# A change to a kernel

A Trainium2 kernel in Tile. Each change is traced through the code before it is run; then its result is given, and at the end why.

## The inputs

From the reference program:

~~~python
D_MODEL = 1024
BATCH = 1
SEQ = 256
DEPTH = 1
HEAD_DIM = 64
MOBA_HEADS = 8
MOBA_WIDTH = MOBA_HEADS * HEAD_DIM
MOBA_BLOCK = 256
MOBA_TOPK = 3
MOBA_Q_CHUNK = 16
DIFF_HEADS = 4
DIFF_QK_DIM = HEAD_DIM
DIFF_V_DIM = 2 * HEAD_DIM
DIFF_WIDTH = DIFF_HEADS * DIFF_V_DIM
MIX_WIDTH = MOBA_WIDTH + DIFF_WIDTH
IN_SPLITS = (MOBA_WIDTH, MOBA_WIDTH, MOBA_WIDTH,
             DIFF_HEADS * 2 * DIFF_QK_DIM, DIFF_HEADS * 2 * DIFF_QK_DIM, DIFF_WIDTH)
IN_COLS = sum(IN_SPLITS)
ATTN_Q_BLOCK = 128
ROPE_THETA = 10000.0
EPS = 1e-6
NEG_INF = -1e30
PEER_HEADS = 8
PEER_NKEYS = 128
PEER_EXPERTS = PEER_NKEYS * PEER_NKEYS
PEER_DK = 256
PEER_HALF = PEER_DK // 2
PEER_TOPK = 16
PEER_TOK_CHUNK = 128
kernel_name = "hymba_moba_diffattn_peer_layer"
_drawn_inputs = setup_inputs
def setup_inputs(seed: int = 0) -> dict:
    key = jax.random.key(seed)
    ks = jax.random.split(key, 20)
    f32 = jnp.float32
    def nrm(k, shape, scale):
        return jax.random.normal(k, shape, f32) * scale
    def gain(k, shape):
        return 1.0 + 0.01 * jax.random.normal(k, shape, f32)
    L = DEPTH
    return {
        "x": jax.random.normal(ks[0], (BATCH, SEQ, D_MODEL), f32),
        "attn_norm": gain(ks[1], (L, D_MODEL)),
        "w_in": nrm(ks[2], (L, D_MODEL, IN_COLS), D_MODEL ** -0.5),
        "q_norm_moba": gain(ks[3], (L, HEAD_DIM)),
        "k_norm_moba": gain(ks[4], (L, HEAD_DIM)),
        "q_norm_diff": gain(ks[5], (L, 2, DIFF_QK_DIM)),
        "k_norm_diff": gain(ks[6], (L, 2, DIFF_QK_DIM)),
        "lambda_q1": nrm(ks[7], (L, DIFF_QK_DIM), 0.1),
        "lambda_k1": nrm(ks[8], (L, DIFF_QK_DIM), 0.1),
        "lambda_q2": nrm(ks[9], (L, DIFF_QK_DIM), 0.1),
        "lambda_k2": nrm(ks[10], (L, DIFF_QK_DIM), 0.1),
        "moba_out_gain": gain(ks[11], (L, MOBA_HEADS, HEAD_DIM)),
        "diff_out_gain": gain(ks[12], (L, DIFF_HEADS, DIFF_V_DIM)),
        "w_out": nrm(ks[13], (L, MIX_WIDTH, D_MODEL), MIX_WIDTH ** -0.5),
        "ffn_norm": gain(ks[14], (L, D_MODEL)),
        "peer_query": nrm(ks[15], (L, D_MODEL, PEER_HEADS * PEER_DK), D_MODEL ** -0.5),
        "peer_sub_keys": nrm(ks[16], (L, PEER_HEADS, 2, PEER_NKEYS, PEER_HALF), PEER_HALF ** -0.5),
        "peer_down": nrm(ks[17], (L, PEER_EXPERTS, D_MODEL), D_MODEL ** -0.5),
        "peer_up": nrm(ks[18], (L, PEER_EXPERTS, D_MODEL), (PEER_HEADS * PEER_TOPK) ** -0.5),
    }
def setup_inputs(seed=0):
    import zlib
    import numpy as np
    out = dict(_drawn_inputs(seed))
    spreads = {}
    factors = {'attn_norm': 4.422,
     'q_norm_moba': 8.0,
     'k_norm_moba': 8.0,
     'q_norm_diff': 8.0,
     'k_norm_diff': 8.0,
     'lambda_k1': 29.152,
     'lambda_q2': 26.11,
     'lambda_k2': 38.515,
     'moba_out_gain': 50.525,
     'diff_out_gain': 64.0,
     'ffn_norm': 64.0,
     'lambda_q1': 8.0}
    for name, (base, spread) in spreads.items():
        noise = np.random.default_rng([zlib.crc32(name.encode()), seed]).standard_normal(out[name].shape)
        drawn = base * np.exp(spread * noise) if base else spread * noise
        out[name] = __import__('jax').numpy.asarray(drawn.astype(out[name].dtype))
    for name, factor in factors.items():
        out[name] = (out[name] * factor).astype(out[name].dtype)
    return out
~~~

## The kernel

This version passes the check below.

~~~python
import math
from contextlib import ExitStack
import numpy as np
import concourse.bass as bass
import concourse.tile as tile
from concourse import mybir
from concourse._compat import with_exitstack
FT = mybir.dt.float32
BF = mybir.dt.bfloat16
FR = mybir.dt.float32r
I32 = mybir.dt.int32
U32 = mybir.dt.uint32
AF = mybir.ActivationFunctionType
OP = mybir.AluOpType
AX = mybir.AxisListType
PSUM = bass.MemoryType.PSUM
P = 128
T = 256
NT = 2
D = 1024
KC = D // P
HD = 64
EPS = 1e-6
NKEY = 128
TOPK = 16
PH = 8
NSEL = PH * TOPK
NEG = -1e30
LAM0 = 0.8 - 0.6 * math.exp(-0.3 * 0)
PAIRS = [(a, b) for a in range(TOPK) for b in range(TOPK) if (a + 1) * (b + 1) <= TOPK]
NCAND = len(PAIRS)
RUNS = ((0, 1, 0, 8), (1, 1, 0, 4), (2, 1, 0, 2), (3, 1, 0, 2), (4, 4, 0, 1),
        (0, 1, 8, 8), (1, 1, 4, 4), (2, 1, 2, 3), (3, 1, 2, 2), (4, 1, 1, 2), (5, 3, 1, 1), (8, 8, 0, 1))
NHALF = 20
SEGS = ((0, 1, 16), (1, 1, 8), (2, 1, 5), (3, 1, 4), (4, 1, 3), (5, 1, 2), (6, 1, 2), (7, 1, 2), (8, 8, 1))
GT = 84
ST = T - GT
T0D = P - GT
RING = 2
RING2 = 2
RING3 = 1
TRING = 7
WRING = 4
HRING = 5
H_R, H_L = ((0, 1, 2), (3, 2, 3), (0, 1, 2), (3, 2, 3), (0, 1, 2), (3, 2, 3), (3, 3, 3)), 4
JA = sum(map(sum, H_R)) + H_L
assert JA % 2 == 0
N_ACT = 2
LO_G = (1,)
OH = 2
H_O = (2,)
U_END = 4
LAST = 1
UB = 3
PRE = 4
S_R = ((1, 1, 2),) * 7
SPL = 2
ACC_V = 0
W_G = 0
TAIL = 3
ACC_H = 0
U_Q = 2.0
@with_exitstack
def hymba_peer_kernel(ctx, tc, xT_d, x_d, an_d, fn_d, fnT_d, win_d, qkg_d, lam_d, og_d, wout_d,
                      wq_d, sk_d, uv_d, dn_d, rope_d, iop_d, outa_d, outb_d):
    nc = tc.nc
    V, S, G, PE = nc.vector, nc.scalar, nc.gpsimd, nc.tensor
    left, right = ExitStack(), ExitStack()
    const = ctx.enter_context(tc.tile_pool(name="const", bufs=1))
    small = ctx.enter_context(tc.tile_pool(name="small", bufs=3))
    psS = ExitStack()
    psA = psS.enter_context(tc.tile_pool(name="psA", bufs=4, space=PSUM))
    psP = ExitStack()
    psB = psP.enter_context(tc.tile_pool(name="psB", bufs=4, space=PSUM))
    gat = ctx.enter_context(tc.tile_pool(name="gat", bufs=RING, side="right"))
    x1p = right.enter_context(tc.tile_pool(name="x1p", bufs=1, side="right"))
    att = right.enter_context(tc.tile_pool(name="att", bufs=1, side="right"))
    aw = right.enter_context(tc.tile_pool(name="aw", bufs=2, side="right"))
    wts = right.enter_context(tc.tile_pool(name="wts", bufs=WRING, side="right"))
    whp = right.enter_context(tc.tile_pool(name="whp", bufs=HRING, side="right"))
    pj = ExitStack()
    pa = pj.enter_context(tc.tile_pool(name="pa", bufs=1, side="right"))
    pw = pj.enter_context(tc.tile_pool(name="pw", bufs=2, side="right"))
    qop = pj.enter_context(tc.tile_pool(name="qop", bufs=4, side="right"))
    def bcast(dst, src, n):
        nc.sync.dma_start(dst, bass.AP(tensor=src.tensor, offset=src.offset, ap=[[0, P], [1, n]]))
    def fetch(key, src, quarters=range(4)):
        raw[key] = []
        for q in quarters:
            w = wts.tile([P, 2, 512], FT, name="w")
            nc.sync.dma_start(w, src[:, 2 * q:2 * q + 2])
            raw[key].append(w.rearrange("p k n -> p (k n)"))
    def high(key):
        W[key] = []
        for w in raw[key]:
            h = whp.tile([P, 2, 512], FR, name="wh")
            S.copy(h.rearrange("p k n -> p (k n)"), w)
            W[key].append(h)
    def low(key):
        for i, w in enumerate(raw.pop(key)):
            h = W[key][i]
            l = whp.tile([P, 2, 512], FR, name="wl")
            (G if i in LO_G else V).tensor_tensor(l.rearrange("p k n -> p (k n)"), w, h.rearrange("p k n -> p (k n)").bitcast(FT),
                            op=OP.subtract)
            W[key][i] = h, l
    def split(key, src, quarters=range(4)):
        fetch(key, src, quarters)
        high(key)
        low(key)
    def ps():
        return psA.tile([P, 512], FT, name="psA")
    xT = [aw.tile([P, KC, P], FT, name=f"xT{t}", tag="ex") for t in range(NT)]
    x2 = [(x1p if t else const).tile([P, D], FT, name=f"x{t}") for t in range(NT)]
    an = pa.tile([P, KC], FT, name="an")
    nc.sync.dma_start(xT[0][:, :4], xT_d[0][:, :4])
    nc.scalar.dma_start(an, an_d)
    fnT = const.tile([P, KC], FT, name="fnT")
    rope = pa.tile([P, NT, 2, HD], FT, name="rope")
    qkg = pa.tile([P, 2, 6, HD], FT, name="qkg")
    lamt = pa.tile([P, 4, HD], FT, name="lamt")
    og = att.tile([P, D], FT, name="og")
    ij = pa.tile([P, P], I32, name="ij")
    G.iota(ij, pattern=[[1, P]], base=0, channel_multiplier=-1)
    ident = const.tile([P, P], FT, name="ident")
    V.tensor_scalar(ident, ij, 0.0, None, op0=OP.is_equal)
    identb = att.tile([P, P], BF, name="identb")
    V.tensor_scalar(identb, ij, 0.0, None, op0=OP.is_equal)
    maskb = att.tile([P, P], BF, name="maskb")
    V.tensor_scalar(maskb, ij, 0.0, NEG, op0=OP.is_gt, op1=OP.mult)
    iota = const.tile([P, NKEY], FT, name="iota")
    G.iota(iota, pattern=[[1, NKEY]], base=0, channel_multiplier=0, allow_small_or_imprecise_dtypes=True)
    def rsqrt(dst, ssq, n, mean):
        v = small.tile([P, n], FT, name="rs_v")
        a = small.tile([P, n], FT, name="rs_a")
        b = small.tile([P, n], FT, name="rs_b")
        V.tensor_scalar(v, ssq, 1.0 / mean, EPS, op0=OP.mult, op1=OP.add)
        V.tensor_scalar(dst.bitcast(I32), v.bitcast(I32), 1, None, op0=OP.arith_shift_right)
        V.tensor_scalar(dst.bitcast(I32), dst.bitcast(I32), -1, 0x5F3759DF, op0=OP.mult, op1=OP.add)
        V.tensor_tensor(a, dst, v, op=OP.mult)
        V.tensor_tensor(a, a, dst, op=OP.mult)
        V.tensor_scalar(b, a, 0.375, -1.25, op0=OP.mult, op1=OP.add)
        V.tensor_tensor(a, a, b, op=OP.mult)
        V.scalar_tensor_tensor(dst, a, 1.875, dst, op0=OP.add, op1=OP.mult)
        V.tensor_tensor(a, dst, v, op=OP.mult)
        V.scalar_tensor_tensor(a, a, -0.5, dst, op0=OP.mult, op1=OP.mult)
        V.scalar_tensor_tensor(dst, a, 1.5, dst, op0=OP.add, op1=OP.mult)
    def bc(t, n):
        return t[:, :, None].to_broadcast([P, t.shape[1], n])
    r1t = att.tile([P, NT], FT, name="r1")
    r1 = [r1t[:, t:t + 1] for t in range(NT)]
    xs, raw = {}, {}
    def gain_x(tt, c):
        V.tensor_tensor(xT[tt][:, c], xT[tt][:, c], an[:, c, None].to_broadcast([P, 4, P]), op=OP.mult)
    def norm_in():
        ss = small.tile([P, NT], FT, name="ss1")
        for tt in range(NT):
            junk = att.tile([P, D], FT, name="junk", tag="pT")
            S.activation(junk, x2[tt], AF.Square, accum_out=ss[:, tt:tt + 1])
        rsqrt(r1t, ss, NT, D)
    def split_x(tt):
        h = pa.tile([P, KC, P], FR, name=f"xh{tt}")
        l = pa.tile([P, KC, P], FR, name=f"xl{tt}")
        for c in (slice(0, 4), slice(4, 8)):
            gain_x(tt, c)
            S.copy(h[:, c], xT[tt][:, c])
            V.tensor_tensor(l[:, c], xT[tt][:, c], h[:, c].bitcast(FT), op=OP.subtract)
        xs[tt] = h, l
    ropeC, ropeS = [], []
    def tables():
        for tt in range(NT):
            c = pa.tile([P, 6, HD], FT, name=f"rC{tt}")
            s = pa.tile([P, 6, HD], FT, name=f"rS{tt}")
            G.tensor_tensor(c, qkg[:, 0], rope[:, tt, 0, None, :].to_broadcast([P, 6, HD]), op=OP.mult)
            G.tensor_tensor(s, qkg[:, 1], rope[:, tt, 1, None, :].to_broadcast([P, 6, HD]), op=OP.mult)
            ropeC.append(c)
            ropeS.append(s)
    nlam = att.tile([P, 1], FT, name="nlam")
    def lambdas():
        le = pa.tile([P, 2], FT, name="le")
        lj = pa.tile([P, HD], FT, name="lj")
        for m in range(2):
            V.scalar_tensor_tensor(lj, lamt[:, 2 * m], 1.0, lamt[:, 2 * m + 1], op0=OP.mult, op1=OP.mult,
                                   accum_out=le[:, m:m + 1])
        S.activation(le, le, AF.Exp)
        V.tensor_tensor(nlam, le[:, 1:2], le[:, 0:1], op=OP.subtract)
        V.tensor_scalar(nlam, nlam, -LAM0, None, op0=OP.add)
        V.tensor_scalar(og[:, 512:], og[:, 512:], 1.0 - LAM0, None, op0=OP.mult)
    scale = HD ** -0.5
    DIFF, MOBA = 0, 1
    GRP = {0: (2, 2), 1: (4, 2), 2: (0, 1), 3: (1, 1)}
    W, qk, vals, pend, soft, outs, mixT = {}, {}, {}, {}, {}, {}, {}
    pps = {}
    def proj(ci):
        for tt in range(NT):
            pps[ci, tt] = psB.tile([P, 512], FT, name="psB")
        for q in range(4):
            wh, wl = W[ci][q]
            for tt in range(NT):
                xh, xl = xs[tt]
                for k in range(2):
                    kk = 2 * q + k
                    p = pps[ci, tt]
                    PE.matmul(p, lhsT=xh[:, kk], rhs=wh[:, k], start=(kk == 0), stop=False)
                    PE.matmul(p, lhsT=xl[:, kk], rhs=wh[:, k], start=False, stop=False)
                    PE.matmul(p, lhsT=xh[:, kk], rhs=wl[:, k], start=False, stop=(kk == KC - 1))
    def evac(ci, tt):
        p = pps.pop((ci, tt))
        if ci >= 4:
            v = att.tile([P, 512], FT, name=f"v{ci}_{tt}")
            S.activation(v, p, AF.Copy, scale=r1[tt])
            vals[ci - 4, tt] = v
            return
        pr = pw.tile([P, 8, HD], FT, name="pr")
        S.activation(pr.rearrange("p h d -> p (h d)"), p, AF.Copy, scale=r1[tt])
        sq = aw.tile([P, 8, HD], FT, name="sq")
        S.activation(sq.rearrange("p h d -> p (h d)"), p, AF.Square, scale=r1[tt])
        ss = small.tile([P, 8], FT, name="ssq")
        V.tensor_reduce(ss, sq, axis=AX.X, op=OP.add)
        rs = small.tile([P, 8], FT, name="rsq")
        rsqrt(rs, ss, 8, HD)
        g0, n = GRP[ci]
        nh = 8 // n
        o = qop.tile([P, 8, HD], FT, name="qo")
        t = pa.tile([P, 8, HD], FT, name="qt", tag="qt")
        prv, ov, tv = (a.rearrange("p (h m) d -> p h m d", m=n) for a in (pr, o, t))
        for m in range(n):
            for hf in range(2):
                a = slice(hf * 32, hf * 32 + 32)
                b = slice(32 - hf * 32, 64 - hf * 32)
                G.tensor_tensor(tv[:, :, m, a], prv[:, :, m, b],
                                ropeS[tt][:, None, g0 + m, a].to_broadcast([P, nh, 32]), op=OP.mult)
            V.tensor_tensor(ov[:, :, m], prv[:, :, m],
                            ropeC[tt][:, None, g0 + m, :].to_broadcast([P, nh, HD]), op=OP.mult)
        G.tensor_tensor(o, o, t, op=OP.add)
        V.tensor_tensor(o, o, bc(rs, HD), op=OP.mult)
        pend[ci, tt] = o
    def turn(ci, tt):
        of = pend.pop((ci, tt)).rearrange("p h d -> p (h d)")
        pt = ps().rearrange("p (a b) -> p a b", b=P)
        for b in range(4):
            PE.transpose(pt[:, b], of[:, b * P:(b + 1) * P], ident)
        q = att.tile([P, 4, P], FT, name=f"qk{ci}_{tt}" if ci % 2 else f"qk{ci}")
        S.copy(q, pt)
        qk[ci, tt] = q
    def scores(tt, grp):
        cq = 2 * grp
        qT = qk[cq, tt]
        nk = (tt + 1) * P
        hb = 512 // nk
        ex = aw.tile([P, 8, nk], FT, name="ex")
        mx = small.tile([P, 8], FT, name="mx")
        z = small.tile([P, 8], FT, name="z")
        for b0 in range(0, 8, 2 * hb):
            pss = [ps().rearrange("p (a b) -> p a b", b=nk) for _ in range(2)]
            for j in range(hb):
                for par in range(2):
                    hd = b0 + 2 * j + par
                    p = pss[par]
                    rows = slice(64 * par, 64 * par + 64)
                    if tt:
                        PE.matmul(p[:, j, :P], lhsT=qT[rows, hd // 2], rhs=qk[cq + 1, 0][rows, hd // 2],
                                  start=True, stop=True)
                    PE.matmul(p[:, j, tt * P:], lhsT=identb, rhs=maskb, start=True, stop=False)
                    PE.matmul(p[:, j, tt * P:], lhsT=qT[rows, hd // 2], rhs=qk[cq + 1, tt][rows, hd // 2],
                              start=False, stop=True)
            for par in range(2):
                m = mx[:, b0 + par:b0 + 2 * hb:2]
                V.tensor_reduce(m, pss[par], axis=AX.X, op=OP.max)
                V.tensor_scalar(m, m, -scale, None, op0=OP.mult)
                for j in range(hb):
                    hd = b0 + 2 * j + par
                    S.activation(ex[:, hd], pss[par][:, j], AF.Exp, scale=scale, bias=mx[:, hd:hd + 1],
                                 accum_out=z[:, hd:hd + 1])
        rz = small.tile([P, 8], FT, name="rz")
        V.reciprocal(rz, z)
        if grp == DIFF:
            cf = small.tile([P, 4], FT, name="cf")
            rzv = rz.rearrange("p (h m) -> p h m", m=2)
            V.tensor_scalar(cf, rzv[:, :, 1], nlam, None, op0=OP.mult)
            for h in range(4):
                V.tensor_scalar(ex[:, 2 * h], ex[:, 2 * h], rz[:, 2 * h:2 * h + 1], None, op0=OP.mult)
                V.scalar_tensor_tensor(ex[:, 2 * h], ex[:, 2 * h + 1], cf[:, h:h + 1], ex[:, 2 * h],
                                       op0=OP.mult, op1=OP.add)
        soft[tt, grp] = ex, rz
    def probsT(tt, grp):
        ex, rz = soft.pop((tt, grp))
        nm, step = (4, 2) if grp == DIFF else (8, 1)
        nb = tt + 1
        blocks = [(h, kb) for h in range(nm) for kb in range(nb)]
        pT = att.tile([P, nm * nb, P], FT, name="pT", tag="pT")
        for i0 in range(0, len(blocks), 4):
            pt = ps().rearrange("p (a b) -> p a b", b=P)
            for j, (h, kb) in enumerate(blocks[i0:i0 + 4]):
                PE.transpose(pt[:, j], ex[:, h * step, kb * P:(kb + 1) * P], ident)
            S.copy(pT[:, i0:i0 + 4], pt)
        soft[tt, grp] = pT, rz
    def attend(tt, grp):
        pT, rz = soft.pop((tt, grp))
        nm, dv = (4, 128) if grp == DIFF else (8, 64)
        nb = tt + 1
        po = ps().rearrange("p (a b) -> p a b", b=dv)
        for h in range(nm):
            for kb in range(nb):
                PE.matmul(po[:, h], lhsT=pT[:, h * nb + kb],
                          rhs=vals[grp, kb][:, h * dv:(h + 1) * dv], start=(kb == 0), stop=(kb == nb - 1))
        o = aw.tile([P, nm, dv], FT, name="ao")
        sq = aw.tile([P, nm, dv], FT, name="sq")
        ss = small.tile([P, nm], FT, name="ssq")
        rs = small.tile([P, nm], FT, name="rsq")
        if grp == DIFF:
            S.copy(o, po)
            V.tensor_scalar(sq, o, 2.0 ** 67, -2.0 ** 67, op0=OP.min, op1=OP.max)
            S.activation(sq, sq, AF.Square, scale=2.0 ** -8)
            V.tensor_reduce(ss, sq, axis=AX.X, op=OP.add)
            fin = small.tile([P, nm], FT, name="fin")
            V.tensor_scalar(fin, ss, 2.0 ** 112, None, op0=OP.is_lt)
            V.tensor_scalar(ss, ss, 2.0 ** 112, None, op0=OP.min)
            rsqrt(rs, ss, nm, dv * 2.0 ** -16)
            V.tensor_tensor(rs, rs, fin, op=OP.mult)
        else:
            V.tensor_tensor(o, po, bc(rz, dv), op=OP.mult)
            S.activation(sq, o, AF.Square)
            V.tensor_reduce(ss, sq, axis=AX.X, op=OP.add)
            rsqrt(rs, ss, nm, dv)
        c0 = 512 * (1 - grp)
        V.tensor_tensor(o, o, bc(rs, dv), op=OP.mult)
        of = o.rearrange("p h d -> p (h d)")
        V.tensor_tensor(of, of, og[:, c0:c0 + 512], op=OP.mult)
        outs[tt, grp] = of
    def mixturn(tt, grp):
        of = outs.pop((tt, grp))
        pt = ps().rearrange("p (a b) -> p a b", b=P)
        for b in range(4):
            PE.transpose(pt[:, b], of[:, b * P:(b + 1) * P], ident)
        mh = aw.tile([P, 4, P], FR, name="mh")
        ml = aw.tile([P, 4, P], FR, name="ml")
        S.copy(mh, pt)
        V.tensor_tensor(ml, pt, mh.bitcast(FT), op=OP.subtract)
        mixT[tt, grp] = mh, ml
    wops = {}
    def wout(tt, grp):
        mh, ml = mixT.pop((tt, grp))
        for n in range(2):
            if grp == MOBA:
                wops[tt, n] = psB.tile([P, 512], FT, name="psB") if 2 * tt + n < 4 else ps()
            for i in range(4):
                wh, wl = W["o", n, 1 - grp][i // 2]
                w = wops[tt, n]
                PE.matmul(w, lhsT=mh[:, i], rhs=wh[:, i % 2], start=(grp == MOBA and i == 0), stop=False)
                PE.matmul(w, lhsT=ml[:, i], rhs=wh[:, i % 2], start=False, stop=False)
                PE.matmul(w, lhsT=mh[:, i], rhs=wl[:, i % 2], start=False, stop=(grp == DIFF and i == 3))
    xn, xgT, r2 = {}, {}, {}
    xnTd = const.tile([P, KC, ST], FT, name="xnTd", tag="xnTd")
    x2T = const.tile([P, KC, ST], FT, name="x2T")
    def resid(tt):
        for n in range(2):
            c = slice(n * 512, (n + 1) * 512)
            V.tensor_tensor(x2[tt][:, c], wops.pop((tt, n)), x2[tt][:, c], op=OP.add)
        xgT[tt] = rt1.tile([P, KC, P], FT, name=f"xgT{tt}")
        for c0 in range(0, KC, 4):
            pt = ps().rearrange("p (a b) -> p a b", b=P)
            for b in range(4):
                PE.transpose(pt[:, b], x2[tt][:, (c0 + b) * P:(c0 + b + 1) * P], ident)
            V.tensor_tensor(xgT[tt][:, c0:c0 + 4], pt, fnT[:, c0:c0 + 4, None].to_broadcast([P, 4, P]), op=OP.mult)
            if tt:
                S.copy(x2T[:, c0:c0 + 4, :P], pt)
            else:
                S.copy(x2T[:, c0:c0 + 4, P:], pt[:, :, GT:])
    def norm(tt):
        junk = aw.tile([P, D], FT, name="junk", tag="ex")
        ss = small.tile([P, 1], FT, name="ss1")
        S.activation(junk, x2[tt], AF.Square, accum_out=ss)
        r2[tt] = const.tile([P, 1], FT, name=f"r2_{tt}")
        rsqrt(r2[tt], ss, 1, D)
        xn[tt] = const.tile([P, D], FT, name="xn0") if tt == 0 else aw.tile([P, D], FT, name="xn1", tag="ex")
        V.scalar_tensor_tensor(xn[tt], x2[tt], r2[tt], fn, op0=OP.mult, op1=OP.mult)
    def turnx(tt):
        for c0 in range(0, KC, 4):
            pt = ps().rearrange("p (a b) -> p a b", b=P)
            for b in range(4):
                PE.transpose(pt[:, b], xn[tt][:, (c0 + b) * P:(c0 + b + 1) * P], ident)
            if tt:
                S.copy(xnTd[:, c0:c0 + 4, :P], pt)
            else:
                S.copy(xnTd[:, c0:c0 + 4, P:], pt[:, :, GT:])
    A, B = 0, 1
    fetch(2, win_d[2], (0,))
    nc.sync.dma_start(xT[0][:, 4:], xT_d[0][:, 4:])
    nc.sync.dma_start(xT[1], xT_d[1])
    split_x(A)
    high(2)
    low(2)
    first = W[2]
    split(2, win_d[2], (1, 2, 3))
    W[2] = first + W[2]
    split_x(B)
    nc.scalar.dma_start(rope, rope_d)
    nc.sync.dma_start(x2[0], x_d[0:P])
    nc.sync.dma_start(x2[1], x_d[P:])
    norm_in()
    split(5, win_d[5])
    bcast(qkg, qkg_d, 2 * 6 * HD)
    tables()
    proj(2)
    evac(2, A)
    evac(2, B)
    bcast(lamt, lam_d, 4 * HD)
    bcast(og, og_d, D)
    nc.sync.dma_start(fnT, fnT_d)
    split(3, win_d[3])
    proj(5)
    evac(5, A)
    evac(5, B)
    lambdas()
    split(0, win_d[0])
    turn(2, A)
    proj(3)
    evac(3, A)
    evac(3, B)
    split(4, win_d[4])
    turn(3, A)
    scores(A, MOBA)
    proj(0)
    evac(0, A)
    evac(0, B)
    turn(2, B)
    turn(3, B)
    scores(B, MOBA)
    split(1, win_d[1])
    probsT(A, MOBA)
    proj(4)
    evac(4, A)
    evac(4, B)
    turn(0, A)
    attend(A, MOBA)
    for n in range(2):
        split(("o", n, 0), wout_d[n], (0, 1))
    probsT(B, MOBA)
    proj(1)
    evac(1, A)
    evac(1, B)
    attend(B, MOBA)
    mixturn(A, MOBA)
    turn(1, A)
    scores(A, DIFF)
    turn(0, B)
    turn(1, B)
    scores(B, DIFF)
    mixturn(B, MOBA)
    probsT(A, DIFF)
    pj.close()
    rt1 = left.enter_context(tc.tile_pool(name="rt1", bufs=1))
    rt = left.enter_context(tc.tile_pool(name="rt", bufs=2))
    scp = left.enter_context(tc.tile_pool(name="scp", bufs=3))
    fn = rt1.tile([P, D], FT, name="fn", tag="s2")
    bcast(fn, fn_d, D)
    wout(A, MOBA)
    attend(A, DIFF)
    probsT(B, DIFF)
    wout(B, MOBA)
    attend(B, DIFF)
    for n in range(2):
        split(("o", n, 1), wout_d[n], (2, 3))
    mixturn(A, DIFF)
    wout(A, DIFF)
    resid(A)
    norm(A)
    mixturn(B, DIFF)
    wout(B, DIFF)
    resid(B)
    norm(B)
    iop = rt1.tile([P, NCAND], FT, name="iop")
    bcast(iop, iop_d, NCAND)
    sk = rt1.tile([P, 2 * PH, NKEY], FT, name="sk")
    nc.scalar.dma_start(sk, sk_d)
    eid = const.tile([P, NSEL], I32, name="eid")
    gate = [const.tile([P, NSEL], FT, name=f"gate{t}") for t in range(NT)]
    ef = [const.tile([P, NSEL], FT, name=f"ef{t}") for t in range(NT)]
    qs, scs, rs1 = {}, {}, {}
    def load_q(c4, pool, tag):
        W["q", c4] = []
        for i in range(4):
            W["q", c4].append(pool.tile([P, 2, 512], FT, name="wq", tag=tag))
            nc.sync.dma_start(W["q", c4][i], wq_d[c4][:, 2 * i:2 * i + 2])
    def query(tt, c4):
        w = W["q", c4]
        q = rt.tile([P, 4, P], FT, name="qs")
        p = ps().rearrange("p (a b) -> p a b", b=P)
        for c in range(4):
            for k in range(KC):
                PE.matmul(p[:, c], lhsT=w[k // 2][:, k % 2, c * P:(c + 1) * P], rhs=xgT[tt][:, k],
                          start=(k == 0), stop=(k == KC - 1))
        S.copy(q, p)
        qs[tt, c4] = q
    def keys(tt, c4):
        sc = scp.tile([P, 4, NKEY], FT, name="sc")
        p = ps().rearrange("p (a b) -> p a b", b=NKEY)
        q = qs.pop((tt, c4))
        for c in range(4):
            PE.matmul(p[:, c], lhsT=q[:, c], rhs=sk[:, c4 * 4 + c], start=True, stop=True)
        S.activation(sc.rearrange("p a b -> p (a b)"), p.rearrange("p a b -> p (a b)"), AF.Copy, scale=r2[tt])
        scs[tt, c4] = sc
    def sums(eng, dst, src, runs):
        o = 0
        for a0, na, b0, nb in runs:
            d = dst[:, :, o:o + na * nb]
            if na == 1:
                eng.tensor_tensor(d, src[:, :, 1, b0:b0 + nb], src[:, :, 0, a0:a0 + 1].to_broadcast([P, 2, nb]), op=OP.add)
            else:
                eng.tensor_tensor(d, src[:, :, 0, a0:a0 + na], src[:, :, 1, b0:b0 + 1].to_broadcast([P, 2, na]), op=OP.add)
            o += na * nb
    def route1(tt, c4):
        sc = scs.pop((tt, c4))
        ts_ = rt1.tile([P, 2, 2, TOPK], FT, name="tops", tag="tops")
        ti = rt1.tile([P, 2, 2, TOPK], U32, name="topi", tag="topi")
        s2 = rt1.tile([P, 4, NKEY], FT, name="s2", tag="s2")
        hm = [(ts_[:, n // 2, n % 2], ti[:, n // 2, n % 2], sc[:, n], s2[:, n]) for n in range(4)]
        for t, i, a, b in hm:
            V.max(t[:, :8], a)
        for t, i, a, b in hm:
            V.max_index(i[:, :8], t[:, :8], a)
        for t, i, a, b in hm:
            V.match_replace(b, t[:, :8], a, -3.0e38)
        for t, i, a, b in hm:
            V.max(t[:, 8:], b)
        for t, i, a, b in hm:
            V.max_index(i[:, 8:], t[:, 8:], b)
        tf = rt.tile([P, 2, 2, TOPK], FT, name="tf")
        V.tensor_copy(tf, ti)
        V.tensor_scalar(tf[:, :, 0], tf[:, :, 0], float(NKEY), None, op0=OP.mult)
        cs = rt1.tile([P, 2, NCAND], FT, name="cs", tag="cs")
        ci = rt.tile([P, 2, NCAND], FT, name="ci")
        sums(G, ci, tf, RUNS)
        sums(V, cs, ts_, [(a0, na, 0, nb) for a0, na, nb in SEGS])
        yield
        best = rt1.tile([P, 2, TOPK], FT, name="best", tag="best")
        pos = rt1.tile([P, 2, TOPK], U32, name="pos", tag="pos")
        s3 = rt1.tile([P, 2, NCAND], FT, name="s3", tag="s3")
        for h in range(2):
            V.max(best[:, h, :8], cs[:, h])
        for h in range(2):
            V.max_index(pos[:, h, :8], best[:, h, :8], cs[:, h])
        for h in range(2):
            V.match_replace(s3[:, h], best[:, h, :8], cs[:, h], -3.0e38)
        for h in range(2):
            V.max(best[:, h, 8:], s3[:, h])
        for h in range(2):
            V.max_index(pos[:, h, 8:], best[:, h, 8:], s3[:, h])
        posf = rt1.tile([P, 2, TOPK], FT, name="posf", tag="posf")
        V.tensor_copy(posf, pos)
        hits = []
        for k0, n in ((0, NHALF), (8, NCAND)):
            e = rt.tile([P, 2, 8, n], FT, name=f"hit{k0}")
            V.tensor_tensor(e, iop[:, None, None, :n].to_broadcast([P, 2, 8, n]),
                            posf[:, :, k0:k0 + 8, None].to_broadcast([P, 2, 8, n]), op=OP.is_equal)
            for h in range(2):
                G.tensor_tensor(e[:, h], e[:, h], ci[:, h, None, :n].to_broadcast([P, 8, n]), op=OP.mult)
            hits.append(e)
        c0 = c4 * 2 * TOPK
        g = gate[tt][:, c0:c0 + 2 * TOPK].rearrange("p (h k) -> p h k", h=2)
        V.tensor_tensor(g, best, best[:, :, 0:1].to_broadcast([P, 2, TOPK]), op=OP.subtract)
        S.activation(g, g, AF.Exp)
        rs1[tt, c4] = hits, g
        yield
    def route2(tt, c4):
        hits, g = rs1.pop((tt, c4))
        c0 = c4 * 2 * TOPK
        fv = ef[tt][:, c0:c0 + 2 * TOPK].rearrange("p (h k) -> p h k", h=2)
        for i, e in enumerate(hits):
            V.tensor_reduce(fv[:, :, 8 * i:8 * i + 8], e, axis=AX.X, op=OP.add)
        if tt == 0:
            V.tensor_copy(eid[:, c0:c0 + 2 * TOPK], ef[tt][:, c0:c0 + 2 * TOPK])
        gz = small.tile([P, 2], FT, name="gz")
        V.tensor_reduce(gz, g, axis=AX.X, op=OP.add)
        V.reciprocal(gz, gz)
        V.tensor_tensor(g, g, bc(gz, TOPK), op=OP.mult)
    rows, dots, pool = {}, {}, {}
    rings, made = [gat] * RING, [0]
    def issue():
        while made[0] < NSEL and rings:
            k = made[0]
            made[0] += 1
            pool[k] = rings.pop(0)
            rows[k] = pool[k].tile([P, 2 * D], FT, name="uv")
            G.indirect_dma_start(out=rows[k][:GT], out_offset=None, in_=uv_d,
                                 in_offset=bass.IndirectOffsetOnAxis(ap=eid[:GT, k:k + 1], axis=0))
    def finish(k):
        uv, h = rows.pop(k), dots.pop(k)
        S.activation(h, h, AF.Gelu)
        S.activation(h, h, AF.Copy, scale=gate[0][:GT, k:k + 1])
        if k % 4 < (ACC_V if ng[0] == ST else ACC_H if halves[1:] else 0):
            V.scalar_tensor_tensor(x2[0][:GT], uv[:GT, D:], h, x2[0][:GT], op0=OP.mult, op1=OP.add)
        else:
            S.activation(uv[:GT, D:], uv[:GT, D:], AF.Copy, scale=h)
            G.tensor_tensor(x2[0][:GT], x2[0][:GT], uv[:GT, D:], op=OP.add)
        rings.append(pool.pop(k))
        issue()
    def slots():
        issue()
        for k in range(NSEL):
            h = small.tile([P, 1], FT, name="hdot")[:GT]
            V.scalar_tensor_tensor(rows[k][:GT, :D], rows[k][:GT, :D], 1.0, xn[0][:GT], op0=OP.mult, op1=OP.mult,
                                   accum_out=h)
            dots[k] = h
            if k:
                finish(k - 1)
            yield k
        finish(NSEL - 1)
        yield NSEL
    slot = slots()
    done = [0]
    def gather(n):
        for _ in range(min(n, NSEL + 1 - done[0])):
            next(slot)
            done[0] += 1
    halves, nh, ng, nu = [], [0], [0], [0]
    def weight(j, n=1):
        return halves[0][:, j:j + n] if j < JA else halves[1][:, j - JA:j - JA + n]
    def hidden(n):
        for _ in range(n):
            j, g = nh[0], ng[0]
            if j >= JA * len(halves) and j < JA or j >= NKEY or j >= JA and len(halves) < 2:
                return
            nh[0] += 1
            nu[0] += 1
            w = tabs[0].tile([P, KC, P], FT, name="dn", tag="tab")
            nc.sync.dma_start(w, dn_d[j])
            p = ps()
            for k in range(KC):
                PE.matmul(p[:, :ST], lhsT=w[:, k], rhs=xnTd[:, k], start=(k == 0), stop=(k == KC - 1))
            wt = weight(j)[:, 0]
            if g:
                h = tabs[1].tile([P, ST], FT, name="h")
                S.activation(h[:, :g], p[:, :g], AF.Gelu)
            if g < ST:
                S.activation(wt[:, g:], p[:, g:ST], AF.Gelu)
            if g:
                V.tensor_tensor(wt[:, :g], h[:, :g], wt[:, :g], op=OP.mult)
    tabs = []
    load_q(0, wts, "w")
    query(0, 0)
    keys(0, 0)
    turnx(B)
    turnx(A)
    list(route1(0, 0))
    query(1, 0)
    route2(0, 0)
    gather(1)
    right.close()
    psP.close()
    tabs += [ctx.enter_context(tc.tile_pool(name=n, bufs=b, side="right"))
             for n, b in (("tab", TRING), ("hp", 3))]
    wa = ctx.enter_context(tc.tile_pool(name="wa", bufs=1, side="right"))
    halves.append(wa.tile([P, JA, ST], FT, name="wa"))
    lst = ctx.enter_context(tc.tile_pool(name="lst", bufs=1, side="right"))
    gat2 = ctx.enter_context(tc.tile_pool(name="gat2", bufs=RING2, side="right"))
    rings += [gat2] * RING2
    ctx.enter_context(left)
    lists = {}
    def turnlist(tt):
        t0 = 0 if tt else GT
        n = P - t0
        lt = lst.tile([P, 3, n], FT, name=f"lt{tt}")
        ei = lst.tile([P, n], I32, name="ei")
        li = lt.bitcast(I32)
        p = ps().rearrange("p (a b) -> p a b", b=P)
        PE.transpose(p[:, 0], ef[tt], ident)
        PE.transpose(p[:, 1], gate[tt], ident)
        V.tensor_copy(ei, p[:, 0, t0:])
        S.copy(lt[:, 2], p[:, 1, t0:])
        V.tensor_scalar(li[:, 0], ei, 7, None, op0=OP.arith_shift_right)
        V.tensor_scalar(li[:, 1], ei, 127, None, op0=OP.bitwise_and)
        V.tensor_copy(lt[:, :2], li[:, :2])
        lists[tt] = lt
    ctx.enter_context(tc.manual_schedule())
    order = [(1, 0), (0, 1), (1, 1), (0, 2), (1, 2), (0, 3), (1, 3)]
    load_q(1, tabs[0], "tab")
    keys(1, 0)
    for n, o in enumerate(order):
        r = route1(*o)
        c4 = o[1] + 1
        if o[0] and c4 < 4:
            query(0, c4)
            query(1, c4)
        next(r)
        gather(S_R[n][0])
        if o[0] and c4 < 4:
            keys(0, c4)
            keys(1, c4)
        hidden(H_R[n][0])
        next(r)
        gather(S_R[n][1])
        hidden(H_R[n][1])
        if n:
            route2(*order[n - 1])
        gather(S_R[n][2])
        hidden(H_R[n][2])
        if not o[0] and c4 < 4:
            load_q(c4, tabs[0], "tab")
    turnlist(0)
    hidden(H_L)
    route2(*order[-1])
    turnlist(1)
    left.close()
    gp = ctx.enter_context(tc.tile_pool(name="gp", bufs=1))
    halves.append(gp.tile([P, NKEY - JA, ST], FT, name="wb"))
    rings += [ctx.enter_context(tc.tile_pool(name="gat3", bufs=RING3))] * RING3
    ohs = ExitStack()
    oh = ohs.enter_context(tc.tile_pool(name="oh", bufs=OH))
    cols = [(1, t) for t in range(P)] + [(0, t) for t in range(T0D)]
    def onehots(q):
        ab = oh.tile([P, 2, 4, NKEY], FT, name="oab")
        l, t0 = cols[q]
        for m, n in ((1, N_ACT), (0, 4)):
            V.tensor_tensor(ab[:, m, :n], iota[:, None, :].to_broadcast([P, n, NKEY]),
                            lists[l][:, m, t0:t0 + n, None].to_broadcast([P, n, NKEY]), op=OP.is_equal)
        for i in range(N_ACT):
            S.activation(ab[:, 1, i], ab[:, 1, i], AF.Copy, scale=lists[l][:, 2, t0 + i:t0 + i + 1])
        for i in range(N_ACT, 4):
            V.tensor_scalar(ab[:, 1, i], iota, lists[l][:, 1, t0 + i:t0 + i + 1], lists[l][:, 2, t0 + i:t0 + i + 1],
                            op0=OP.is_equal, op1=OP.mult)
        return ab[:, 0], ab[:, 1]
    nu[0], u0, s0 = 0, nh[0], done[0]
    def pace():
        gather(max(0, s0 + int(nu[0] * (NSEL + 1 - s0) / (2 * NKEY - u0 + U_Q * ST / 4 - U_END)) - done[0]))
    ahead = [onehots(q) for q in range(0, 4 * OH, 4)]
    for q in range(0, ST, 4):
        a, b = ahead.pop(0)
        p = ps().rearrange("p (a b) -> p a b", b=NKEY)
        for i in range(4):
            PE.matmul(p[:, i], lhsT=a[:, i], rhs=b[:, i], start=True, stop=True)
        if q + 4 * OH < ST:
            ahead.append(onehots(q + 4 * OH))
        for j0, j1, done_ in ((0, JA, True), (JA, nh[0], True), (nh[0], NKEY, False)):
            if j1 > j0:
                o = weight(j0, j1 - j0)[:, :, q:q + 4].rearrange("p j t -> p t j")
                if done_:
                    V.tensor_tensor(o, o, p[:, :, j0:j1], op=OP.mult)
                else:
                    S.copy(o, p[:, :, j0:j1])
        ng[0] = q + 4
        hidden(H_O[q // 4 % len(H_O)])
        nu[0] += U_Q
        pace()
    ohs.close()
    usp = ctx.enter_context(tc.tile_pool(name="usp", bufs=UB))
    ups, parts, wps = {}, {}, {}
    def load_up(j):
        if j < NKEY:
            ups[j] = tabs[0].tile([P, D], FT, name="up", tag="tab")
            nc.sync.dma_start(ups[j], uv_d.rearrange("(i j) d -> j i d", j=NKEY)[j, :, D:])
    def split_up(j):
        if j < NKEY:
            u = ups.pop(j)
            uh = usp.tile([P, D], FR, name="uh")
            ul = usp.tile([P, D], FR, name="ul")
            S.copy(uh, u)
            V.tensor_tensor(ul, u, uh.bitcast(FT), op=OP.subtract)
            parts[j] = uh, ul
    def split_w(j):
        if j < NKEY and j % 2 == 0:
            m = j % (KC // 2)
            wp, w = wpr[:, m:m + 2], weight(j, 2)
            S.copy(wp[:, :, :ST], w)
            WL.tensor_tensor(wp[:, :, ST:], w, wp[:, :, :ST].bitcast(FT), op=OP.subtract)
    def add(j, c):
        (uh, ul), wp = parts[j], wpr[:, j % (KC // 2)]
        m = slice(c * P, (c + 1) * P)
        PE.matmul(acc[c], lhsT=uh[:, m], rhs=wp, start=(j == 0), stop=False)
        PE.matmul(acc[c][:, :ST], lhsT=ul[:, m], rhs=wp[:, :ST], start=False, stop=(j == NKEY - 1))
    WL = G if W_G else V
    hidden(NKEY - TAIL - nh[0])
    for j in range(PRE):
        load_up(j)
        if j == 1:
            hidden(NKEY)
    for j in range(SPL):
        split_up(j)
    wpr = const.tile([P, KC // 2, 2 * ST], FR, name="wpr", tag="xnTd")
    split_w(0)
    psS.close()
    psO = ctx.enter_context(tc.tile_pool(name="psO", bufs=1, space=PSUM))
    acc = [psO.tile([P, 512], FT, name=f"acc{c}")[:, :2 * ST] for c in range(KC)]
    for j in range(NKEY):
        load_up(j + PRE)
        split_up(j + SPL)
        split_w(j + 2)
        if j < NKEY - LAST:
            for c in range(KC):
                add(j, c)
        nu[0] += 1
        pace()
    gather(NSEL + 1)
    nc.sync.dma_start(outa_d, x2[0][:GT])
    for c in range(KC):
        for j in range(NKEY - LAST, NKEY):
            add(j, c)
        o = x2T[:, c]
        V.tensor_tensor(o, acc[c][:, :ST], o, op=OP.add)
        V.tensor_tensor(o, acc[c][:, ST:], o, op=OP.add)
        if c % 2:
            nc.sync.dma_start(outb_d[:, c - 1:c + 1], x2T[:, c - 1:c + 1])
def kernel(x, attn_norm, w_in, q_norm_moba, k_norm_moba, q_norm_diff, k_norm_diff,
           lambda_q1, lambda_k1, lambda_q2, lambda_k2, moba_out_gain, diff_out_gain,
           w_out, ffn_norm, peer_query, peer_sub_keys, peer_down, peer_up):
    import concourse.bacc as bacc
    from concourse.bass_utils import run_bass_kernel_spmd
    f = lambda a: np.asarray(a)
    x2d = f(x)[0]
    order = [3, 4, 0, 1, 5, 2]
    win = f(w_in)[0].reshape(KC, P, 6, 512).transpose(2, 1, 0, 3)[order]
    wout = f(w_out)[0].reshape(KC, P, 2, 512).transpose(2, 1, 0, 3)
    wq = f(peer_query)[0].reshape(KC, P, 4, 512).transpose(2, 1, 0, 3)
    sk = f(peer_sub_keys)[0].reshape(2 * PH, NKEY, 128).transpose(2, 0, 1)
    uv = np.concatenate([f(peer_down)[0], f(peer_up)[0]], axis=1)
    dn = f(peer_down)[0].reshape(NKEY, NKEY, KC, P).transpose(1, 3, 2, 0)
    qkg = np.concatenate([f(q_norm_moba), f(k_norm_moba), f(q_norm_diff)[0], f(k_norm_diff)[0]], axis=0)
    qkg = np.stack([qkg, np.concatenate([qkg[:, 32:], qkg[:, :32]], axis=1)])
    lam = np.concatenate([f(lambda_q1), f(lambda_k1), f(lambda_q2), f(lambda_k2)], axis=0)
    og = np.concatenate([f(moba_out_gain).reshape(-1), f(diff_out_gain).reshape(-1)])
    inv = 1.0 / (np.float32(10000.0) ** (np.arange(0, HD, 2, dtype=np.float32) / np.float32(HD)))
    ang = np.arange(T, dtype=np.float32)[:, None] * inv[None, :].astype(np.float32)
    cos, sin = np.cos(ang).astype(np.float32), np.sin(ang).astype(np.float32)
    rope = np.stack([np.concatenate([cos, cos], 1), np.concatenate([-sin, sin], 1)], axis=1)
    rope = rope.reshape(NT, P, 2, HD).transpose(1, 0, 2, 3)
    flat = {p: i for i, p in enumerate(PAIRS)}
    iop = np.array([flat[a, b] for a0, na, b0, nb in RUNS for a in range(a0, a0 + na) for b in range(b0, b0 + nb)],
                   np.float32)
    ins = [
        ("xT", x2d.T.reshape(KC, P, NT, P).transpose(2, 1, 0, 3)),
        ("x", x2d),
        ("an", f(attn_norm)[0].reshape(KC, P).T),
        ("fn", f(ffn_norm)[0]),
        ("fnT", f(ffn_norm)[0].reshape(KC, P).T),
        ("win", win),
        ("qkg", qkg),
        ("lam", lam),
        ("og", og),
        ("wout", wout),
        ("wq", wq),
        ("sk", sk),
        ("uv", uv),
        ("dn", dn),
        ("rope", rope),
        ("iop", iop),
    ]
    nc = bacc.Bacc("TRN2", target_bir_lowering=False, num_devices=1)
    arrays, args = {}, []
    for name, a in ins:
        a = np.ascontiguousarray(a)
        arrays[f"in_{name}_dram"] = a
        args.append(nc.dram_tensor(f"in_{name}_dram", a.shape, mybir.dt.from_np(a.dtype), kind="ExternalInput").ap())
    args.append(nc.dram_tensor("out_0_dram", (GT, D), FT, kind="ExternalOutput").ap())
    args.append(nc.dram_tensor("out_1_dram", (P, KC, ST), FT, kind="ExternalOutput").ap())
    with tile.TileContext(nc) as tc:
        hymba_peer_kernel(tc, *args)
    r = run_bass_kernel_spmd(nc, [arrays], core_ids=[0])
    top, rest = r.results[0]["out_0_dram"], r.results[0]["out_1_dram"]
    rest = rest.transpose(2, 1, 0).reshape(ST, D)
    return np.concatenate([top, rest[P:], rest[:P]], axis=0).reshape(1, T, D)
~~~

## The check

Each version is built for the chip and then run in the instruction-level simulator with its race detector on. The run must end, and the outputs must be finite and agree with the reference within bounds. A version can fail by a data race, a semaphore race, a deadlock, NaN or inf, wrong values, a read of memory that it has not written, or a refusal by the build. The simulator fills memory that was never written with NaN and refuses most reads of bytes that still belong to an earlier tile. Tile gives a tile its slot at its first write; tiles of one tag take their slots in the order in which the code first writes them, while other ready work may be reordered; a deadlock over slots is found when the kernel is built. The race detector takes semaphore waits and drains, with what follows from them, as order. Queue order serves between TensorE's matmuls and transposes, except in the row-tile case below; on another engine it does not order a compute instruction's write after an earlier compute instruction's read, whatever the distance. It also counts as data races, when nothing orders them, two engines on one PSUM bank and 32-partition quadrant, reads included; two matmuls from different row tiles of one tiling mode into one bank and quadrant; and two Pool instructions in which different Q7 cores both read or both write the same 16 partitions, the cores being counted from each operand's start partition. A wait on an engine's compute instruction covers its earlier compute instructions. Most reads of SBUF or PSUM bytes last written under another tensor's name are refused, padding included.

## Change 1, to the kernel above

~~~diff
--- before.py
+++ after.py
@@ -56,6 +56,7 @@
 S_R = ((1, 1, 2),) * 7
 SPL = 2
 ACC_V = 0
+QB = 3
 W_G = 0
 TAIL = 3
 ACC_H = 0
@@ -125,6 +126,8 @@
     V.tensor_scalar(ident, ij, 0.0, None, op0=OP.is_equal)
     identb = att.tile([P, P], BF, name="identb")
     V.tensor_scalar(identb, ij, 0.0, None, op0=OP.is_equal)
+    ones = att.tile([P, P], FT, name="ones")
+    V.memset(ones, 1.0)
     maskb = att.tile([P, P], BF, name="maskb")
     V.tensor_scalar(maskb, ij, 0.0, NEG, op0=OP.is_gt, op1=OP.mult)
     iota = const.tile([P, NKEY], FT, name="iota")
@@ -372,17 +375,16 @@
         S.activation(junk, x2[tt], AF.Square, accum_out=ss)
         r2[tt] = const.tile([P, 1], FT, name=f"r2_{tt}")
         rsqrt(r2[tt], ss, 1, D)
-        xn[tt] = const.tile([P, D], FT, name="xn0") if tt == 0 else aw.tile([P, D], FT, name="xn1", tag="ex")
-        V.scalar_tensor_tensor(xn[tt], x2[tt], r2[tt], fn, op0=OP.mult, op1=OP.mult)
+        if tt == 0:
+            xn[tt] = const.tile([P, D], FT, name="xn0")
+            V.scalar_tensor_tensor(xn[tt], x2[tt], r2[tt], fn, op0=OP.mult, op1=OP.mult)
     def turnx(tt):
-        for c0 in range(0, KC, 4):
-            pt = ps().rearrange("p (a b) -> p a b", b=P)
-            for b in range(4):
-                PE.transpose(pt[:, b], xn[tt][:, (c0 + b) * P:(c0 + b + 1) * P], ident)
-            if tt:
-                S.copy(xnTd[:, c0:c0 + 4, :P], pt)
-            else:
-                S.copy(xnTd[:, c0:c0 + 4, P:], pt[:, :, GT:])
+        dg = aw.tile([P, P], FT, name="dg", tag="ao")
+        V.tensor_scalar(dg, ident, r2[tt], None, op0=OP.mult)
+        p = ps()[:, :P]
+        PE.matmul(p, lhsT=ones, rhs=dg, start=True, stop=True)
+        dst, t0 = (xnTd[:, :, :P], 0) if tt else (xnTd[:, :, P:], GT)
+        V.tensor_tensor(dst, xgT[tt][:, :, t0:], p[:, None, t0:].to_broadcast([P, KC, P - t0]), op=OP.mult)
     A, B = 0, 1
     fetch(2, win_d[2], (0,))
     nc.sync.dma_start(xT[0][:, 4:], xT_d[0][:, 4:])
@@ -492,6 +494,28 @@
                           start=(k == 0), stop=(k == KC - 1))
         S.copy(q, p)
         qs[tt, c4] = q
+    def split_q(c4):
+        for i in range(4):
+            w = W["q", c4][i]
+            h = qw.tile([P, 2, 512], FR, name="qh")
+            l = qw.tile([P, 2, 512], FR, name="ql")
+            S.copy(h, w)
+            V.tensor_tensor(l, w, h.bitcast(FT), op=OP.subtract)
+            W["q", c4][i] = h, l
+    def query2(c4):
+        pq = [ps().rearrange("p (c t) -> p c t", c=2) for _ in range(2)]
+        for k in range(KC):
+            h, l = W["q", c4][k // 2]
+            for c in range(4):
+                p, m = pq[c // 2][:, c % 2], slice(c * P, (c + 1) * P)
+                PE.matmul(p, lhsT=h[:, k % 2, m], rhs=xq[:, 0, k], start=(k == 0), stop=False)
+                PE.matmul(p, lhsT=h[:, k % 2, m], rhs=xq[:, 1, k], start=False, stop=False)
+                PE.matmul(p, lhsT=l[:, k % 2, m], rhs=xq[:, 0, k], start=False, stop=(k == KC - 1))
+        for tt in range(NT):
+            q = rt.tile([P, 4, P], FT, name="qs")
+            for i in range(2):
+                S.copy(q[:, 2 * i:2 * i + 2], pq[i][:, :, tt * P:(tt + 1) * P])
+            qs[tt, c4] = q
     def keys(tt, c4):
         sc = scp.tile([P, 4, NKEY], FT, name="sc")
         p = ps().rearrange("p (a b) -> p a b", b=NKEY)
@@ -656,6 +680,14 @@
     gat2 = ctx.enter_context(tc.tile_pool(name="gat2", bufs=RING2, side="right"))
     rings += [gat2] * RING2
     ctx.enter_context(left)
+    qx = ExitStack()
+    xqp = qx.enter_context(tc.tile_pool(name="xqp", bufs=1, side="right"))
+    qw = qx.enter_context(tc.tile_pool(name="qw", bufs=QB, side="right"))
+    xq = xqp.tile([P, 2, KC, T], FR, name="xq")
+    for tt in range(NT):
+        m = slice(tt * P, (tt + 1) * P)
+        S.copy(xq[:, 0, :, m], xgT[tt])
+        V.tensor_tensor(xq[:, 1, :, m], xgT[tt], xq[:, 0, :, m].bitcast(FT), op=OP.subtract)
     lists = {}
     def turnlist(tt):
         t0 = 0 if tt else GT
@@ -676,12 +708,14 @@
     order = [(1, 0), (0, 1), (1, 1), (0, 2), (1, 2), (0, 3), (1, 3)]
     load_q(1, tabs[0], "tab")
     keys(1, 0)
+    split_q(1)
     for n, o in enumerate(order):
         r = route1(*o)
         c4 = o[1] + 1
+        if n in (1, 3):
+            load_q(c4, tabs[0], "tab")
         if o[0] and c4 < 4:
-            query(0, c4)
-            query(1, c4)
+            query2(c4)
         next(r)
         gather(S_R[n][0])
         if o[0] and c4 < 4:
@@ -694,9 +728,11 @@
         if n:
             route2(*order[n - 1])
         gather(S_R[n][2])
+        if n in (1, 3):
+            split_q(c4)
         hidden(H_R[n][2])
-        if not o[0] and c4 < 4:
-            load_q(c4, tabs[0], "tab")
+        if n == 5:
+            qx.close()
     turnlist(0)
     hidden(H_L)
     route2(*order[-1])
~~~

### Trace

1. Hunks in order.
 - `QB = 3` is a new ring size.
 - `ones` is a [128,128] fp32 tile in `att`.
 - `norm` builds `xn` only for tt 0.
 - `turnx` becomes one matmul of `ones` with a diagonal `dg` (tag `ao`), then one V multiply from `xgT` into `xnTd`.
 - `split_q` writes four `qh` and four `ql` tiles per c4. `query2` uses two `ps()` tiles and writes `qs`.
 - Pools `xqp` and `qw` open on the right, and `xq` is filled from `xgT`.
 - The route loop moves `load_q` to the head of trips 1 and 3, `split_q` to before the third `hidden`, and closes `qx` at trip 5.

2. Space at projection time, where `ones` adds 512 bytes.
 - const 22880, small 1248, gat 16384, x1p 4096, att 33856, aw 32768, wts 16384, whp 40960, pa 30528, pw 4096, qop 8192.
 - The total is 211392 of about 208 KiB, so it fits. With the left pools (22432 + 14400 + 6144 = 42976) in place of pa, pw and qop it is 211552, which also fits.

3. Space in the routing phase.
 - Right: gat 16384, tab 28672, hp 2112, wa 46*688 = 31648, lst 2592, gat2 16384, xq 16384, qw 3*2*4096 = 24576, together 138752.
 - Adding 42976, 22880 and 1248 gives 205856. It fits by about 7 KB.

4. Is `turnx` sound?
 - `dg` is `ident` times r2, so `ones.T @ dg` holds r2[t] in column t on every partition.
 - `xgT` is x2 transposed times `fnT`, hence the product equals the transposed xn.
 - The destinations are [:, :, :128] for tt 1 and [:, :, 128:172] for tt 0 from column 84. Widths are 128 and 44, as declared.
 - V has one PSUM input and one SBUF input, which is legal. `ones` and `dg` are read before `right.close()`. `xn[1]` has no remaining reader, since `slots` reads `xn[0]` only.

5. Is `xq` written before use, and is its pool closed late enough?
 - Both tt halves of both parts are written right after the pool opens.
 - `query2` runs at trips 0, 2 and 4 with c4 = 1, 2, 3. `qx.close()` comes at the end of trip 5, and `qx` holds the topmost right pools. This closes.

6. Are the weights present for each `query2`?
 - Trip 0 uses `split_q(1)`.
 - Trip 1 is (0,1), so c4 = 2: load at its head, split at its end, used at trip 2.
 - Trip 3 is (0,2), so c4 = 3, used at trip 4. The indices agree.
 - `tab` has 7 slots. Each `load_q` takes 4, and w0 to w3 are read by the split.

7. Does the `qw` ring hold what `split_q` writes?
 - The tiles named `qh` form one tag with 3 slots, as do those named `ql`. `split_q` writes four of each before the matching `query2` is issued.
 - `S.copy(h, w)` for i = 3 needs the slot of h0. The last readers of h0 are the k = 0 and 1 matmuls of `query2`, which are later in the code.
 - This stretch lies after `ctx.enter_context(tc.manual_schedule())`. The printed lines do not define that call, but its name says that the written order is kept.
 - If that order is kept across all engines, the request for h3 at trip 0 already cannot be met, because its release is written after it.

8. Suppose instead that only each engine's own order is kept. Trip 0 first.
 - ACT stops at the copy of h3 and V stops soon after, at l3.
 - PE finished `keys(1, 0)` earlier, and its reader stands before the split. `query2(1)` takes two free banks of the four in `psA` and runs k = 0, 1.
 - h0 and l0 are released and h3 proceeds. No cycle here.

9. The same for trips 1 and 2.
 - At the end of trip 1 `split_q(2)` puts h3 on the ACT queue, waiting for the k = 0, 1 matmuls of `query2(2)`.
 - Then `hidden(H_R[1][2])` is `hidden(3)`. It issues three matmul groups into three `psA` slots. Here g = 0, so the reader of each is `S.activation(wt[:, g:], p[:, g:ST], AF.Gelu)`, queued on ACT behind the blocked h3 copy. With ACT's own order kept, as supposed in step 8, these Gelus cannot pass it.
 - Next on PE is `query2(2)`. `pq[0]` takes the fourth slot at k = 0, c = 0. `pq[1]` is first written at k = 0, c = 2 and needs a fifth, with `bufs=4`.
 - That slot is freed only by the first Gelu, which waits behind h3. h3 waits for every reader of h0, including c = 2, 3 at k = 0 and 1. The cycle is closed: pq[1] on Gelu, Gelu on h3, h3 on the matmuls into pq[1].
 - Trip 3 to 4 repeats it, since `H_R[3][2]` is also 3.
 - Only a scheduler free to move the Gelus ahead of the h3 copy would escape it.

10. Are the values of `query2` right where it does run?
 - `pq[i]` is [128, 2, 256] fp32, exactly one 2 KiB bank, with c even in the first half and c odd in the second. The loop has k outside c.
 - At k = 0, c = 0 starts its group and adds two products. c = 1 then issues `start=(k == 0)` into the same bank and clears the written bits of the whole bank on all quadrants.
 - At k = 1 the first matmul of c = 0 finds its bits clear and overwrites. The Trainium skill's PSUM page gives this case: a second open group's first matmul makes the earlier group lose its partial sum.
 - So c = 0 and c = 2 lose their k = 0 share, the scores of those key halves are wrong, and expert choice changes. On a chip this is a certain numeric fault.

11. Other operands.
 - `h` and `l` are float32r written by S and V, and the matmul pairs are FR with FR. Output width 256 is within a bank. `S.copy(q[:, 2 * i:2 * i + 2], ...)` has shape [128, 2, 128] on both sides. The two `qs` tiles fit `rt` with bufs 2. Nothing further is found.

12. Weighing. Two faults stand: the overcommitted `qw` ring under the manual order, and the bank-wide clear in `query2`. The slot cycle is found while the kernel is built, before any value exists. It follows under global order at once, and under per-engine order at trips 1 to 2. The second fault would show first only if the scheduler reorders ACT work past the blocked copy. The forecast is a deadlock over slots, with the second fault as the alternative.

Verdict before the run: it deadlocks (chance of passing: 2 in 100).

### Result

The version deadlocked.

~~~text
DeadlockException: Deadlock detected!
Tile psA_2362 (needed by I-2369, InstMatmult from kernel.py::511) is waiting for a slot of tag 'psA' (without tag= or offset=, a tile's tag is its name) of pool 'psA' (bufs=4); all of that tag's slots are held by psA_2327, psA_2339, psA_2351, psA_2361.
Tile qh_2321 (needed by I-2323, InstTensorCopy from kernel.py::502) is waiting for a slot of tag 'qh' (without tag= or offset=, a tile's tag is its name) of pool 'qw' (bufs=3); all of that tag's slots are held by qh_2309, qh_2313, qh_2317.
Tile wq_2642 (needed by I-2643, InstDMACopy from kernel.py::486) is waiting for a slot of tag 'tab' of pool 'tab' (bufs=7); all of that tag's slots are held by dn_2573, dn_2612, dn_2624, wq_2127, wq_2636, wq_2638, wq_2640.
If the tiles on a line above must be live at the same time, raise bufs= for their tag or give some of them another tag.
  line 891, in kernel: with tile.TileContext(nc) as tc:
~~~

## Trying a fix

Step 9: qh_2321 is h3, held off by qh_2309, qh_2313, qh_2317; psA_2362 is pq[1], behind three hidden banks and psA_2361; wq_2642 is trip 3's load, downstream. QB = 4 would need 214048 of about 212800 bytes, so quarter 3 splits inside query2. Step 10's shared banks are separated too.

~~~diff
--- before.py
+++ after.py
@@ -495,6 +495,6 @@
         S.copy(q, p)
         qs[tt, c4] = q
-    def split_q(c4):
-        for i in range(4):
+    def split_q(c4, quarters=range(QB)):
+        for i in quarters:
             w = W["q", c4][i]
             h = qw.tile([P, 2, 512], FR, name="qh")
@@ -504,9 +504,11 @@
             W["q", c4][i] = h, l
     def query2(c4):
-        pq = [ps().rearrange("p (c t) -> p c t", c=2) for _ in range(2)]
+        pq = [ps()[:, :T] for _ in range(4)]
         for k in range(KC):
+            if k == 2:
+                split_q(c4, range(QB, 4))
             h, l = W["q", c4][k // 2]
             for c in range(4):
-                p, m = pq[c // 2][:, c % 2], slice(c * P, (c + 1) * P)
+                p, m = pq[c], slice(c * P, (c + 1) * P)
                 PE.matmul(p, lhsT=h[:, k % 2, m], rhs=xq[:, 0, k], start=(k == 0), stop=False)
                 PE.matmul(p, lhsT=h[:, k % 2, m], rhs=xq[:, 1, k], start=False, stop=False)
@@ -514,6 +516,6 @@
         for tt in range(NT):
             q = rt.tile([P, 4, P], FT, name="qs")
-            for i in range(2):
-                S.copy(q[:, 2 * i:2 * i + 2], pq[i][:, :, tt * P:(tt + 1) * P])
+            for c in range(4):
+                S.copy(q[:, c], pq[c][:, tt * P:(tt + 1) * P])
             qs[tt, c4] = q
     def keys(tt, c4):
~~~

Three quarters now fit the ring before query2, and h3 is requested after every reader of h0 in the code, so the Gelus precede it on ACT. Four banks take all of psA, but each earlier holder is read by earlier instructions. Each c owns its bank, so no start clears another's bits. SBUF stays at 205856 bytes. w3 keeps one tab slot longer, which the seven allow. The float32r split's precision remains the chief risk. Chance of passing: 83 in 100.

The patched version passed the check.

The run confirms that no slot cycle is left and that the values agree; it was not run on a chip. The patch cures the fault. It gives up splitting the fourth quarter ahead, holds all four `psA` banks in `query2` and makes four copies per `tt` for two. On a chip, starting only the first matmul of each shared bank would be another mend of step 10. Neither mend was tested alone.

## Why change 1 failed

The rule comes from the code and the message: a ring of `QB = 3` slots cannot take a fourth tile until the readers of one of the three before it, here the first, have run, so where each engine's written order is kept, as under `tc.manual_schedule()` here, those readers must not wait on anything queued behind the fourth write. Before the change `query` read the raw weights from `tab`, with no `qw` ring, and finished each `c` before starting the next in the bank.

On a chip. The build stops while the instructions are being ordered, so no program exists and nothing reaches a chip.

The trace in hindsight. The forecast was right, and step 9 decided it. Steps 7 and 9 left open what `tc.manual_schedule()` does, as its body is not printed. The result settles it in part: the build likely got past trip 0's fourth split, so the written order is not kept across engines, and the Gelus were not moved ahead of the copy. The repeat at trips 3 to 4 was not reached.

Step 10's bank-wide clear never ran either. The patched version does not have it, since each `c` has a bank of its own, so its pass shows nothing of what step 10's fault would have done.

To carry over. When a change writes more tiles of a tag than its ring holds before their reader, list what each engine queues between the blocked write and that reader, and count the PSUM slots those instructions hold. With two accumulation groups open in one bank and 32-partition quadrant, check that no `start` clears bits that the other group still adds onto: give each group its own bank, or, on a chip, let only the first matmul there start, with the groups on disjoint columns.
